# A change to a kernel

A Trainium2 kernel in raw Bass. Each change is traced through the code before it is run; then its result is given, and at the end why.

## The inputs

From the reference program:

~~~python
D_MODEL = 1024
BATCH = 1
SEQ = 1024
DEPTH = 1
CHUNK = 64
GDN_HEADS = 4
GDN_DK = 128
GDN_DV = 128
GDN_CONV = 4
SWA_Q_HEADS = 8
SWA_KV_HEADS = 2
SWA_HEAD_DIM = 64
WINDOW = 128
WIN_CHUNKS = WINDOW // CHUNK
D_MIX = GDN_HEADS * GDN_DV + SWA_Q_HEADS * SWA_HEAD_DIM
GDN_QKV = 2 * GDN_HEADS * GDN_DK + GDN_HEADS * GDN_DV
GDN_Z = GDN_HEADS * GDN_DV
SWA_Q = SWA_Q_HEADS * SWA_HEAD_DIM
SWA_KV = SWA_KV_HEADS * SWA_HEAD_DIM
D_PROJ = GDN_QKV + GDN_Z + 2 * GDN_HEADS + SWA_Q + 2 * SWA_KV
N_GROUPS = 4
EXPERTS_PER_GROUP = 4
N_EXPERTS = N_GROUPS * EXPERTS_PER_GROUP
TOP_K = 2
D_EXPERT = 256
EPS = 1e-6
kernel_name = "hybrid_gdn_swa_sink_hier_moe"
_drawn_inputs = setup_inputs
def setup_inputs(seed: int = 0) -> dict:
    key = jax.random.key(seed)
    ks = jax.random.split(key, 20)
    f32 = jnp.float32
    nrm = lambda k, shape, s: jax.random.normal(k, shape, f32) * s
    dt = jnp.exp(jax.random.uniform(ks[4], (DEPTH, GDN_HEADS), f32, np.log(1e-3), np.log(1e-1)))
    return {
        "x": jax.random.normal(ks[0], (BATCH, SEQ, D_MODEL), f32),
        "attn_norm_g": 1.0 + nrm(ks[1], (DEPTH, D_MODEL), 0.02),
        "w_in": nrm(ks[2], (DEPTH, D_MODEL, D_PROJ), D_MODEL ** -0.5),
        "conv_w": nrm(ks[3], (DEPTH, GDN_CONV, GDN_QKV), GDN_CONV ** -0.5),
        "gdn_a_log": jnp.log(jax.random.uniform(ks[5], (DEPTH, GDN_HEADS), f32, 1.0, 16.0)),
        "gdn_dt_bias": dt + jnp.log(-jnp.expm1(-dt)),
        "gdn_out_norm_g": 1.0 + nrm(ks[6], (DEPTH, GDN_DV), 0.02),
        "swa_q_norm_g": 1.0 + nrm(ks[7], (DEPTH, SWA_HEAD_DIM), 0.02),
        "swa_k_norm_g": 1.0 + nrm(ks[8], (DEPTH, SWA_HEAD_DIM), 0.02),
        "swa_sinks": nrm(ks[9], (DEPTH, SWA_Q_HEADS), 0.5),
        "w_out": nrm(ks[10], (DEPTH, D_MIX, D_MODEL), D_MIX ** -0.5),
        "ffn_norm_g": 1.0 + nrm(ks[11], (DEPTH, D_MODEL), 0.02),
        "w_group": nrm(ks[12], (DEPTH, D_MODEL, N_GROUPS), D_MODEL ** -0.5),
        "b_group": nrm(ks[13], (DEPTH, N_GROUPS), 0.01),
        "w_expert": nrm(ks[14], (DEPTH, D_MODEL, N_EXPERTS), D_MODEL ** -0.5),
        "b_expert": nrm(ks[15], (DEPTH, N_EXPERTS), 0.01),
        "w_gate_up": nrm(ks[16], (DEPTH, N_EXPERTS, D_MODEL, 2 * D_EXPERT), D_MODEL ** -0.5),
        "w_down": nrm(ks[17], (DEPTH, N_EXPERTS, D_EXPERT, D_MODEL), D_EXPERT ** -0.5),
    }
def setup_inputs(seed=0):
    import zlib
    import numpy as np
    out = dict(_drawn_inputs(seed))
    spreads = {}
    factors = {'attn_norm_g': 2.721,
     'gdn_out_norm_g': 13.13,
     'swa_q_norm_g': 8.0,
     'swa_k_norm_g': 8.0,
     'swa_sinks': 8.0,
     'b_group': 64.0,
     'b_expert': 64.0,
     'ffn_norm_g': 8.0}
    for name, (base, spread) in spreads.items():
        noise = np.random.default_rng([zlib.crc32(name.encode()), seed]).standard_normal(out[name].shape)
        drawn = base * np.exp(spread * noise) if base else spread * noise
        out[name] = __import__('jax').numpy.asarray(drawn.astype(out[name].dtype))
    for name, factor in factors.items():
        out[name] = (out[name] * factor).astype(out[name].dtype)
    return out
~~~

## The kernel

This version passes the check below. Parts that the changes do not touch are left out, as marked.

~~~python
from collections import namedtuple
from contextlib import ExitStack
import numpy as np
import concourse.bass as bass
from concourse import mybir
F32 = mybir.dt.float32
I32 = mybir.dt.int32
ALU = mybir.AluOpType
ACT = mybir.ActivationFunctionType
AX_X = mybir.AxisListType.X
P = 128
EPS = 1e-6
D = 1024
T = 1024
NT = T // P
KD = D // P
# ... lines 17 to 33 left out
GROUPS, EPG, NE, DE = 4, 4, 16, 256
# ... lines 35 to 39 left out
RING = 4
# ... lines 41 to 53 left out
def build(nc, x, x_turned, attn_norm_g, w_in, conv_w, a_log, dt_bias, out_norm_g, q_norm_g, k_norm_g, sinks,
          w_out, ffn_norm_g, b_group, b_expert, w_router, w_gate_up, w_down, out, dbg=None):
    with ExitStack() as ctx:
        def sb(name, shape, dt=F32):
            return ctx.enter_context(nc.sbuf_tensor(name, [P] + shape, dt))
        def sems(names, about=""):
            return namedtuple("Signals", names)(*[ctx.enter_context(nc.semaphore(about + n)) for n in names.split()])
        h_mid = nc.dram_tensor("h_mid", [T, D], F32).ap()
        w_sb = sb("w_sb", [KD, DPROJ])
        wo_sb = sb("wo_sb", [KD, D])
# ... lines 64 to 68 left out
        gain1 = sb("gain1", [KD])
        gain2 = sb("gain2", [KD])
# ... lines 71 to 79 left out
        w_rt = sb("w_rt", [KD, QUARTER])
# ... lines 81 to 83 left out
        hT = sb("hT", [KD, P])
        xT = sb("xT", [KD, P])
# ... lines 86 to 93 left out
        kd_vt = sb("kd_vt", [2 * H, P])
        kd, vt = kd_vt[:, 0:H, :], kd_vt[:, H:2 * H, :]
# ... lines 96 to 102 left out
        X = sb("X", [H, P])
# ... lines 104 to 114 left out
        free = w_sb[:, :, :].rearrange("p k n -> p (k n)")
        taken, taken_early = [0], [0]
        def part(*shape, early=False):
            n = int(np.prod(shape))
            whole, used = (xT[:, :, :].rearrange("p k n -> p (k n)"), taken_early) if early else (free, taken)
            a = whole[:, used[0]:used[0] + n]
            used[0] += n
            assert taken[0] <= KD * DPROJ and taken_early[0] <= D
# ... lines 123 to 127 left out
        ring = [(part(KD, 2 * DE), part(DE // P, D)) for _ in range(RING - 1)]
# ... lines 129 to 154 left out
        row_d, gate_d = part(SPILL), part(SPILL)
        none, to_f = part(2 * NE), part(2 * NE)
        slot_rows, half_slots, spill_slots = [part(n).bitcast(I32) for n in (NE, 2 * NE, SPILL)]
        y_mix = sb("y_mix", [D])
        sc = sb("sc", [QH, P])
        pT = sb("pT", [QH, P])
        xr = sc[:, :, :].rearrange("p h n -> p (h n)")
        sc_last = xt[:, :].rearrange("p (h n) -> p h n", n=P)
        def scores(t):
            return sc_last if t == NT - 1 else sc
        def late_banks(t):
            return (pm[0], pm[1]) if t == NT - 2 else (pm[6], pm[7])
        def ya_bank(t):
            return pm[6] if t == NT - 2 else pm[2]
        def halves_turned(t, n):
            return NT - 2 + 2 * (t - NT + 2) + n + 1
        def flat(tile):
            return tile[:, :, :].rearrange("p a b -> p (a b)")
        hg = [flat(qkvT)[:, 0:D], xr, y_mix[:, :]]
        hg_half = [flat(t)[:, n * 512:n * 512 + 512] for t in (XT_qkT, V_S) for n in range(2)]
        hgT = flat(ctmp)[:, 0:D].rearrange("p (k n) -> p k n", n=P)
        hgT_half = [flat(ci)[:, c * 512:c * 512 + 512].rearrange("p (k n) -> p k n", n=P) for c in range(2)]
        h_last = flat(ci)[:, 0:D]
        yo = [tail[:, 0:D], xt[:, :], flat(hT)]
        yo_half = [pqkv[:, n * 512:n * 512 + 512] for n in range(3)] + [flat(kd_vt)[:, 0:512]]
        tnh = flat(X)[:, 0:DE]
# ... lines 181 to 186 stand in the diff
        hot_row = [pqkv[:, u * P:(u + 1) * P] for u in range(12)] + [left[:, u * P:(u + 1) * P] for u in range(4, 8)]
        hot_gate = ([xt[:, u * P:(u + 1) * P] for u in range(8)] + [flat(hT)[:, u * P:(u + 1) * P] for u in range(8)])
        n_gu = KD * 2 * DE
        ring.append((flat(wo_sb)[:, 0:n_gu].rearrange("p (k n) -> p k n", k=KD),
                     flat(wo_sb)[:, n_gu:n_gu + 2 * D].rearrange("p (k n) -> p k n", k=2)))
        yT, hT2, r, o, o2 = pT, pT, vt, X, Y
        pm = [ctx.enter_context(nc.psum_tensor(f"pm{i}", [P, 512], F32)) for i in range(8)]
        def heads(bank, n=P):
            return bank[:, 0:4 * n].rearrange("p (h n) -> p h n", h=4)
        def wide(ap4, n=P):
            return ap4.unsqueeze(2).broadcast_to([P, ap4.shape[1], n])
        L = sems("gain1_loaded consts_loaded masks_made weights_ready dve_consts x_loaded xT_loaded xr_loaded mid_stored")
        half_w_loaded = [ctx.enter_context(nc.semaphore(f"half_w_loaded{c}")) for c in range(2)]
        w_loaded = [ctx.enter_context(nc.semaphore(f"w_loaded{c}")) for c in range(NC_)]
        wo_loaded = ctx.enter_context(nc.semaphore("wo_loaded"))
        F = sems("ssx_ready rstd_ready rstd_spread hT_ready chunk_done chunk_copied halo_ready conv_step"
                 " tap_ready conv_done tanh_ready qkvT_ready swa_squared swa_gained qkn_ready u_ready"
                 " exp_ready ln_ready la_ready tz_ready hz_ready gsz_ready front_step scale_step")
        B = sems("kv_turned q_turned sq_ready vt_ready diff_ready dT_exp"
                 " eg_ready kk_done qk_done aT_ready qkT_ready aTm_ready xT0_ready x0_ready y_done"
                 " y_copied z_done zt_done x_updated xT_updated ks_done r_ready v0_done v_ready o2_done kd_ready s_done s_updated"
                 " o_ready ya_ready swa_turned qT_ready kWin_ready kOld_ready vWin_ready scores_done"
                 " sc_ready p_ready p_turned pT_ready pv_done sums_done g_ready sink_exp yb_ready y_turned yT_ready out_done"
                 " xm_ready ss2_ready hm_ready hm_turned hT2_ready quarters_done quarters_ready logits_done lg_ready back_step late_step")
# ... lines 211 to 217 stand in the diff
        half_moved = [ctx.enter_context(nc.semaphore(f"half_moved{b}")) for b in range(HOUT)]
        w1_loaded, w2_loaded = [[ctx.enter_context(nc.semaphore(f"{n}{b}")) for b in range(RING)]
                                for n in "w1_loaded w2_loaded".split()]
        def uses(p, n):
            return p // n + 1
        def nth(i, c=0):
# ... lines 224 to 229 stand in the diff
            return 4 * i + (2, 3, 4, 1)[part] if i < NE else 2 * NE + 2 * i + part + 1
        def added(i, part):
            if i == NE - 1:
                return 4 * i + part + 1
            return 4 * i + (1, 3, 4, 2)[part] if i < NE else 2 * NE + 2 * i + part + 1
        LEFT, RIGHT, FIRST, SECOND = range(4)
        def down_bank(i, n):
            return pm[0] if i == NE - 1 and n else pm[4]
        block = ctx.enter_context(nc.Block())
        def later(t):
            return not isinstance(t, int) or t > 0
        def run_tiles(start, front, body, late, eng):
            start(0)
            front(0)
            body(0, 1, None, 2)
            for i in range(1, NT - 2):
                body(i, i + 1, i - 1, i + 2)
            body(NT - 2, NT - 1, NT - 3, None)
            body(NT - 1, None, NT - 2, None)
            late(NT - 1)
        @block.sync
        def _(sp):
            sp.dma_start(xt[:, :], x[0, 0:P, :]).then_inc(L.x_loaded, 16)
            sp.dma_start(xT[:, :, :], x_turned[0]).then_inc(L.xT_loaded, 16)
            def load_w(c):
                c0, n = CHUNKS[c]
                k = 0
                if c < 2:
                    k = KD // 2
# ... lines 259 to 270 left out
            def load_x(t):
                if later(t):
                    sp.wait_ge(F.ssx_ready, t)
                    sp.dma_start(xt[:, :], x[0, bass.ts(t, P), :]).then_inc(L.x_loaded, 16)
                    sp.wait_ge(F.hT_ready, 2 * t)
                    sp.dma_start(xT[:, :, :], x_turned[t]).then_inc(L.xT_loaded, 16)
            def load_gate_up(i):
                if i >= RING:
                    sp.wait_ge(M.gu_done, nth(i - RING, 2))
                sp.dma_start(ring[i % RING][0],
                             w_gate_up[0, ORDER[i]].rearrange("(k p) n -> p k n", p=P)).then_inc(w1_loaded[i % RING], 16)
            def load_down(i):
                if i >= RING:
                    sp.wait_ge(M.down_done, product(i - RING, FIRST))
                sp.dma_start(ring[i % RING][1],
# ... lines 286 to 321 left out
            with sp.If(spilled > 2 ** NE - 1):
                sp.wait_ge(R.texp_ready, 1)
                for j in range(SPILL):
                    e = sp.value_load(texp[0:1, j:j + 1], min_val=0, max_val=NE - 1)
                    sp.wait_ge(M.gu_done, nth(NE + j) - 1)
                    sp.dma_start(ring[0][0], w_gate_up[0, bass.ds(e, 1)].rearrange("o (k p) n -> p (o k) n", p=P)
                                 ).then_inc(w1_loaded[0], 16)
                    sp.wait_ge(M.down_done, product(NE + j, LEFT) - 1)
                    sp.dma_start(ring[0][1], w_down[0, bass.ds(e, 1)].rearrange("o (k p) n -> p (o k) n", p=P)
# ... lines 331 to 334 left out
        def _(pe):
            def mm(o_, l_, r_, start=True, stop=True):
                return pe.matmul(o_, lhsT=l_, rhs=r_, start=start, stop=stop, skip_group_check=True)
            def turn(o_, in_):
                return pe.transpose(o_, in_, ident[:, :])
            def keep_busy(bank, n):
                for _ in range(n):
                    mm(bank[:, :], ident[:, :], ident[:, None, :].broadcast_to([P, 4, P]))
# ... lines 343 to 347 left out
            def project(t, c, ks=range(KD)):
                c0, n = CHUNKS[c]
                if ks[0] == 0:
                    if c < 2:
                        pe.wait_ge(F.hT_ready, 2 * t + 1 + c)
# ... lines 353 to 358 left out
                if c < 2 and t == 0:
                    for k0 in (0, KD // 2):
                        if k0:
                            pe.wait_ge(w_loaded[c], 16)
                            pe.wait_ge(F.hT_ready, 2)
                        for h in range(H):
                            for k in range(k0, k0 + KD // 2):
                                ins = mm(pm[FIRST_BANKS[c][h]][:, 0:P], w_sb[:, k, c0 + h * P:c0 + (h + 1) * P],
                                         hT[:, k, :], k == 0, k == KD - 1)
                elif c < 3:
                    for h in range(H):
                        for k in ks:
                            if c == h == 0 and k == KD // 2:
                                pe.wait_ge(F.hT_ready, 2 * t + 2)
                            ins = mm(pm[BANK[c]][:, h * P:(h + 1) * P], w_sb[:, k, c0 + h * P:c0 + (h + 1) * P], hT[:, k, :],
                                     k == 0, k == KD - 1)
                else:
                    for k in ks:
                        ins = mm(pm[BANK[c]][:, 0:n], hT[:, k, :], w_sb[:, k, c0:c0 + n], k == 0, k == KD - 1)
                if ks[-1] == KD - 1:
# ... lines 379 to 388 left out
            def turn_y(t):
                pe.wait_ge(B.ya_ready, t + 1)
                pe.wait_ge(B.yb_ready, t + 1)
                for k in range(KD):
                    ins = turn(pm[6 + k // 4][:, (k % 4) * P:(k % 4 + 1) * P], y_mix[:, k * P:(k + 1) * P])
                ins.then_inc(B.y_turned, 1)
            def out_half(t, n, ks=range(KD), first=0, last=KD - 1):
# ... lines 396 to 399 left out
            def turn_xm(t):
                for n in range(2):
                    pe.wait_ge(B.xm_ready, 2 * t + n + 1)
                    for k in range(4):
                        ins = turn(late_banks(t)[n][:, k * P:(k + 1) * P], xr[:, (4 * n + k) * P:(4 * n + k + 1) * P])
                    ins.then_inc(B.hm_turned, 1)
            def logits(t):
                for k in range(KD):
# ... lines 408 to 428 left out
            def turn_kv(t):
# ... lines 430 to 435 left out
                for h in range(H):
                    turn(pm[2][:, h * P:(h + 1) * P], qkvT[:, H + h, :])
                for h in range(H):
                    ins = turn(pm[3][:, h * P:(h + 1) * P], qkvT[:, 2 * H + h, :])
# ... lines 440 to 445 left out
            def turn_g(t):
                pe.wait_ge(B.g_ready, t + 1)
                for h in range(H):
                    ins = turn(pm[5][:, h * P:(h + 1) * P], bs[:, 12 + h:13 + h].broadcast_to([P, P]))
                ins.then_inc(B.sums_done, 1)
            def window_rows(t):
                pe.wait_ge(B.yb_ready, t + 1)
                for k in range(4, KD):
                    ins = turn(pm[7][:, (k % 4) * P:(k % 4 + 1) * P], y_mix[:, k * P:(k + 1) * P])
# ... lines 455 to 458 left out
                out_half(t, 0, range(4, KD), 4, 3)
                if t == NT - 2:
# ... lines 461 to 464 left out
                    out_half(t, 1, range(6, KD), 4, 3)
                else:
                    out_half(t, 1, range(4, KD), 4, 3)
                pe.wait_ge(B.ya_ready, t + 1)
                for k in range(4):
                    ins = turn(ya_bank(t)[:, k * P:(k + 1) * P], y_mix[:, k * P:(k + 1) * P])
# ... lines 471 to 480 left out
            def body(t, nx, pv, nn):
# ... lines 482 to 485 left out
                def ahead(c, ks=range(KD)):
# ... lines 487 to 502 left out
                if pv is not None and nx is not None:
# ... lines 504 to 506 left out
                    out_half(pv, 0, range(3, KD))
# ... lines 508 to 534 left out
                for l in range(n):
# ... lines 536 to 564 left out
                    elif l == 2:
# ... lines 566 to 568 left out
                        for g in range(GRP):
                            turn(pm[6][:, g * P:(g + 1) * P],
                                 qkn[:, KVH * g:KVH * g + KVH, :].rearrange("p h d -> p (h d)"))
                        turn(pm[7][:, 0:P], qkn[:, QH:QH + KVH, :].rearrange("p h d -> p (h d)")).then_inc(B.swa_turned, 1)
                        pe.wait_ge(B.r_ready, t + 1)
                        for h in range(H):
                            ins = turn(pm[4][:, h * P:(h + 1) * P], qkvT[:, h, :])
                        ins.then_inc(B.q_turned, 1)
                    elif l == 3:
                        ahead(3, range(4, KD))
                        ahead(4, range(0, 2))
                    elif l == 4:
                        ahead(4, range(2, KD))
                    elif l == 5:
                        pe.wait_ge(B.p_ready, t + 1)
                        for h in range(QH):
                            ins = turn(pm[6 + h // 4][:, (h % 4) * P:(h % 4 + 1) * P], scores(t)[:, h, :])
# ... lines 586 to 637 left out
                ahead(5, range(4, KD))
# ... lines 639 to 691 left out
            def nothing(bank):
                return pe.transpose(bank[LO, 0:CH], eye[LO, :], ident[LO, LO])
            def if_filled(i, c, bank, products, signal):
                e = ORDER[i]
                with pe.If((spilled, thirds)[c] % 2 ** (e + 1) > 2 ** e - 1):
                    products().then_inc(signal, 1)
                with pe.Else():
                    nothing(bank).then_inc(signal, 1)
            def if_filled_both(i, banks, free, products, signal):
                e = ORDER[i]
                free(0)
                with pe.If(spilled % 2 ** (e + 1) > 2 ** e - 1):
                    products(0).then_inc(signal, 1)
                    free(1)
                    with pe.If(thirds % 2 ** (e + 1) > 2 ** e - 1):
                        products(1).then_inc(signal, 1)
                    with pe.Else():
                        nothing(banks[1]).then_inc(signal, 1)
                with pe.Else():
                    nothing(banks[0]).then_inc(signal, 2)
            def weights(i):
                return (0, NE // RING + i - NE) if i >= NE else (i % RING, i // RING)
            def turn_rows(i):
                pe.wait_ge(gathered[i % IN], 16 * uses(i, IN))
                if i == NE:
                    pe.wait_ge(M.y_ready, added(i - 1, RIGHT))
                if i:
                    pe.wait_ge(M.hT_ready, rows_copied(i, 0) - 2)
                for k in range(KD):
                    ins = turn(pm[k // 4][:, (k % 4) * P:(k % 4 + 1) * P], hg[i % IN][:, k * P:(k + 1) * P])
                ins.then_inc(M.turned, 1)
            def turn_halves(i):
                def products(c):
                    u = 2 * i + c
                    pe.wait_ge(half_gathered[u % HIN], 16 * uses(u, HIN))
                    for k in range(4):
                        ins = turn(pm[c][:, k * P:(k + 1) * P], hg_half[u % HIN][:, k * P:(k + 1) * P])
                    return ins
                if_filled_both(i, pm[0:2], lambda c: None, products, M.turned)
            def gate_up(i):
                w, n = weights(i)
                bank = pm[2 + i % 2]
# ... lines 734 to 752 stand in the diff
                            ins = mm(pm[6 + c][half, :], hgT_half[c][:, k, half], ring[w][0][:, 4 * d + k, :], k == 0, k == 3)
                    return ins
# ... lines 755 to 771 stand in the diff
                    pe.wait_ge(M.y_ready, added(i, LEFT))
                for k in range(DE // P):
                    ins = mm(down_bank(i, n)[:, :], gluT[i % 2][:, k, :], ring[w][1][:, k, n * 512:(n + 1) * 512], k == 0, k == 1)
                ins.then_inc(M.down_done, 1)
            def down_half(i, c):
# ... lines 777 to 783 stand in the diff
                    pe.wait_ge(R.table_ready, 1)
                def products():
                    for k in range(DE // P):
                        for n, half in enumerate(HALVES):
                            ins = mm(bank[half, :], gluT_half[c][:, k, :], ring[w][1][:, k, n * 512:(n + 1) * 512], k == 0, k == 1)
                    return ins
                if_filled(i, c, bank, products, M.down_done)
            keep_busy(pm[3], 1)
            turn_rows(0)
            keep_busy(pm[3], 1)
            for i in range(NE + 1):
                if i < NE:
                    gate_up(i)
                if i < NE:
                    turn_halves(i)
                if i == 0:
                    sum_gates()
                if i == NE:
                    down(i - 1, 0)
                    down(i - 1, 1)
                    down_half(i - 1, 0)
                    down_half(i - 1, 1)
                    continue
                if i:
                    down_half(i - 1, 1)
                    down(i - 1, 0)
                gate_up_halves(i)
                if i == 0:
# ... lines 812 to 817 stand in the diff
                combine(i)
            with pe.If(spilled > 2 ** NE - 1):
# ... lines 820 to 825 stand in the diff
        def _(act):
            def square_x(t):
                act.wait_ge(L.x_loaded, 16 * t + 16)
                act.activation(pT[:, :, :], xt[:, :].rearrange("p (k n) -> p k n", n=P), ACT.Square,
                               accum_out=fs[:, 0:1]).then_inc(F.ssx_ready, 1)
            def copy_chunk(t, c):
                c0, n = CHUNKS[c]
                act.wait_ge(F.chunk_done, 6 * t + c + 1)
                if c < 3:
                    if c == 0:
                        act.wait_ge(F.halo_ready, t + 1)
                    if t == 0 and c < 2:
                        for h in range(H):
                            ins = act.activation(ci[:, H * c + h, HALO:HALO + P], pm[FIRST_BANKS[c][h]][:, 0:P], ACT.Copy)
                    else:
                        ins = act.activation(ci[:, H * c:H * c + H, HALO:HALO + P], heads(pm[BANK[c]]), ACT.Copy)
                    ins.then_inc(F.chunk_copied, 1)
                    return
                if c == 3 and later(t):
                    act.wait_ge(F.gsz_ready, t)
                    act.wait_ge(F.qkn_ready, t)
                    act.wait_ge(F.la_ready, t)
                    act.wait_ge(B.vWin_ready, t)
                act.activation(tail[:, c0 - 3 * HP:c0 - 3 * HP + n], pm[BANK[c]][:, 0:n], ACT.Copy).then_inc(F.chunk_copied, 1)
            def first_tap(t):
                for i in range(3 * H):
                    ins = act.activation(cv[:, i, :], ci[:, i, 0:P], ACT.Copy, scale=cw[:, 0, i:i + 1])
# ... lines 853 to 870 left out
            def silu(t):
                act.wait_ge(F.conv_done, t + 1)
                act.activation(ctmp[:, :, :], cv[:, :, :], ACT.Tanh).then_inc(F.tanh_ready, 1)
            def sum_squares(turned, to):
                for h in range(H):
                    ins = act.activation(ctmp[:, 2 * H + h, :], turned[:, h * P:(h + 1) * P], ACT.Square,
# ... lines 877 to 894 left out
            def copy_yT(t):
                act.wait_ge(B.y_turned, t + 1)
                act.activation(yT[:, 0:4, :], heads(pm[6]), ACT.Copy)
                act.activation(yT[:, 4:8, :], heads(pm[7]), ACT.Copy).then_inc(B.yT_ready, 1)
# ... lines 899 to 901 left out
            def copy_quarters(t):
                act.wait_ge(B.quarters_done, t + 1)
                act.activation(lg_sums[:, :], late_banks(t)[0][:, 0:P], ACT.Copy).then_inc(B.quarters_ready, 1)
            def copy_yb(t):
                act.wait_ge(B.y_turned, halves_turned(t, 0))
                act.activation(yT[:, 4:8, :], heads(pm[7]), ACT.Copy).then_inc(B.yT_ready, 1)
            def copy_ya(t):
                act.wait_ge(B.y_turned, halves_turned(t, 1))
                act.activation(yT[:, 0:4, :], heads(ya_bank(t)), ACT.Copy).then_inc(B.yT_ready, 1)
            def late(t):
                copy_yb(t)
                act.wait_ge(B.back_step, LAST_ROOTS)
                act.activation(h_last, xr, ACT.Copy, scale=fs[:, 46:47]).then_inc(B.hm_ready, 1)
# ... lines 915 to 918 left out
                act.activation(y_mix[:, :], xr, ACT.Copy, scale=bs[:, 89:90]).then_inc(B.hm_ready, 1)
            def body(t, nx, pv, nn):
# ... lines 921 to 928 left out
                act.activation(vt[:, :, :], heads(pm[3]), ACT.Copy).then_inc(B.vt_ready, 1)
# ... lines 930 to 939 left out
                for l in range(len(LEVELS)):
                    act.wait_ge(B.y_done, 6 * t + l + 1)
                    rows_ = HI if l == len(LEVELS) - 1 else slice(0, P)
                    act.activation(Yd[rows_], heads(pm[3], CH)[rows_], ACT.Copy).then_inc(B.y_copied, 1)
# ... lines 944 to 948 left out
                    if l == 2:
                        act.wait_ge(B.swa_turned, t + 1)
                        act.activation(qT[:, :, :], heads(pm[6]), ACT.Copy).then_inc(B.qT_ready, 1)
                        act.wait_ge(B.kOld_ready, t + 1)
                        act.activation(kWin[:, 0:3:2, :], pm[7][:, 0:P].rearrange("p (a b) -> p a b", a=2),
                                       ACT.Copy).then_inc(B.kWin_ready, 1)
# ... lines 955 to 971 left out
                act.activation(pT[:, 0:4, :], heads(pm[6]), ACT.Copy)
                act.activation(pT[:, 4:8, :], heads(pm[7]), ACT.Copy).then_inc(B.pT_ready, 1)
# ... lines 974 to 980 left out
                if nx is None:
# ... lines 982 to 984 left out
                    act.activation(rank.rearrange("p t e -> p (t e)"), pm[1][:, 0:AHEAD * NE],
                                   ACT.Copy).then_inc(A.rank_ready, 1)
# ... lines 987 to 994 left out
                        (g_out, out_norm_g.broadcast_to([P, P])),
                        (dtb, dt_bias.broadcast_to([P, H])),
                        (sink, sinks.broadcast_to([P, QH])),
                        (gqk[:, 0:DH], q_norm_g.broadcast_to([P, DH])),
                        (gqk[:, DH:2 * DH], k_norm_g.broadcast_to([P, DH])),
                        (gain2[:, :], ffn_norm_g),
                        (b_rt[:, 0:GROUPS], b_group.broadcast_to([P, GROUPS])),
                        (b_rt[:, GROUPS:NL], b_expert.broadcast_to([P, NE])),
                        (w_rt[:, :, :], w_router)):
                    act.dma_start(dst, src).then_inc(L.consts_loaded, 16)
            def start(t):
                act.dma_start(gain1[:, :], attn_norm_g).then_inc(L.gain1_loaded, 16)
                square_x(t)
                load_consts()
            def gate_hot(u):
                act.activation(hot_gate[u], hot_row[u], ACT.Copy,
                               scale=gate_by_row[:, u // NT, u % NT:u % NT + 1]).then_inc(R.gate_hots, 1)
            run_tiles(start, front, body, late, act)
            act.wait_ge(A.hots, TOPK * AHEAD + 1)
            for u in EARLY_HOTS:
                gate_hot(u)
            act.wait_ge(R.exp_in, 1)
            act.activation(ex[:, AHEAD:NT, :], ex[:, AHEAD:NT, :], ACT.Exp).then_inc(R.exp_out, 1)
            act.wait_ge(R.hots, len(LATE_HOTS) + 1)
            for u in LATE_HOTS:
                gate_hot(u)
# ... lines 1021 to 1037 stand in the diff
            for i in range(NE):
# ... lines 1039 to 1049 stand in the diff
                count = [0]
                def step(ins):
                    count[0] += 1
                    ins.then_inc(sem, 1)
                    v.wait_ge(sem, per * t + more + count[0])
                return step, count
            def rsqrt(step, y, a, tmp, src, scale, plus=None):
                if plus is None:
                    step(v.tensor_scalar(a, src, scale, EPS, ALU.mult, ALU.add))
                else:
                    step(v.scalar_tensor_tensor(a, src, scale, plus, ALU.mult, ALU.add))
                roots(step, y, a, tmp)
            def roots(step, y, a, tmp):
                step(v.tensor_scalar(y.bitcast(I32), a.bitcast(I32), 1, None, ALU.logical_shift_right))
                step(v.tensor_scalar(y.bitcast(I32), y.bitcast(I32), -1, RSQRT_MAGIC, ALU.mult, ALU.add))
                for _i in range(3):
                    step(v.tensor_tensor(tmp, y, y, ALU.mult))
                    step(v.scalar_tensor_tensor(tmp, tmp, -0.5, a, ALU.mult, ALU.mult))
                    step(v.scalar_tensor_tensor(y, tmp, 1.5, y, ALU.add, ALU.mult))
            def rsqrt_one(step, y, a, tmp, src, scale):
                step(v.tensor_scalar(a, src, scale, EPS, ALU.mult, ALU.add))
                step(v.tensor_scalar(y.bitcast(I32), a.bitcast(I32), 1, None, ALU.logical_shift_right))
                step(v.tensor_scalar(y.bitcast(I32), y.bitcast(I32), -1, RSQRT_MAGIC, ALU.mult, ALU.add))
                for c in (1, -2):
                    step(v.scalar_tensor_tensor(tmp, y, a, y, ALU.mult, ALU.mult))
                    step(v.scalar_tensor_tensor(y, tmp, -3.0 * c * c, y, ALU.add, ALU.mult))
                c = 16
# ... lines 1077 to 1160 left out
            class Front:
# ... lines 1162 to 1177 left out
                def copy_hT(self):
# ... lines 1179 to 1182 left out
                    for b in range(2):
                        v.tensor_tensor(hT[:, 4 * b:4 * b + 4, :], xT[:, 4 * b:4 * b + 4, :],
                                        pm[2][:, 0:P].unsqueeze(1).broadcast_to([P, 4, P]), ALU.mult).then_inc(F.hT_ready, 1)
# ... lines 1186 to 1224 left out
                def silu(self):
                    v.wait_ge(F.tanh_ready, self.t + 1)
# ... lines 1227 to 1517 left out
            def copy_rows(i):
                v.wait_ge(M.turned, nth(i))
                if i:
                    v.wait_ge(M.gu_done, nth(i - 1))
                for n in range(2):
                    v.tensor_tensor(hgT[:, 4 * n:4 * n + 4, :], heads(pm[n]), wide(gain2[:, 4 * n:4 * n + 4]),
                                    ALU.mult).then_inc(M.hT_ready, 1)
# ... lines 1525 to 1560 left out
                tt(past, spill_to.unsqueeze(1).broadcast_to([P, SPILL, NE]), over_last(iota_f[:, 0:SPILL], NE), ALU.is_le)
                step(v.tensor_reduce(texp_f, past, AX_X, ALU.add))
                step(v.tensor_scalar(base_f, texp_f, float(NE - 1), None, ALU.min))
                v.tensor_copy(texp, base_f).then_inc(R.texp_ready, 1)
                v.wait_ge(R.texp_ready, 1)
                tt(past, past, spill_to.unsqueeze(1).broadcast_to([P, SPILL, NE]), ALU.mult)
                step(v.tensor_reduce(base_f, past, AX_X, ALU.max))
                tt(comb_f, iota_f[:, 2:SPILL + 2], base_f, ALU.subtract)
                step(v.scalar_tensor_tensor(comb_f, comb_f, float(NE), texp_f, ALU.mult, ALU.add))
                step(v.tensor_scalar(texp_f, texp_f, NE - 0.5, 1000.0, ALU.is_gt, ALU.mult))
                tt(comb_f, comb_f, texp_f, ALU.add)
                for j in range(0, SPILL, 4):
                    n = min(4, SPILL - j)
                    tt(sel_eq[:, 0:n, :], iota_f.unsqueeze(1).broadcast_to([P, n, P]), over_last(comb_f[:, j:j + n], P),
                       ALU.is_equal)
                    for src, dst in ((0, row_d), (1, gate_d)):
                        tt(sel_in[:, 0:n, :], sel_eq[:, 0:n, :], table[:, src:src + 1, :].broadcast_to([P, n, P]), ALU.mult)
                        step(v.tensor_reduce(dst[:, j:j + n], sel_in[:, 0:n, :], AX_X, ALU.add))
                rows_of(row_d, SPILL, spill_slots).then_inc(R.spill_ready, 1)
            by_half = gain2.rearrange("p (d k) -> p k d", d=2).unsqueeze(3).broadcast_to([P, 4, 2, CH])
            def copy_half(i, c):
                v.wait_ge(M.turned, nth(i, c + 1))
                if i:
                    v.wait_ge(M.gu_done, nth(i - 1, c + 1))
                v.tensor_tensor(hgT_half[c].rearrange("p k (d n) -> p k d n", d=2),
                                heads(pm[c]).rearrange("p k (d n) -> p k d n", d=2), by_half,
                                ALU.mult).then_inc(M.hT_ready, 1)
# ... lines 1588 to 1599 stand in the diff
                    v.wait_ge(M.down_done, product(i - 1, FIRST + c))
                t = tnh_half[c]
# ... lines 1602 to 1608 stand in the diff
                v.wait_ge(y_moved[i % OUT], 32 * uses(i, OUT) - 16)
                v.wait_ge(M.down_done, product(i, n))
                v.scalar_tensor_tensor(y, down_bank(i, n)[:, :], gate, y, ALU.mult, ALU.add).then_inc(M.y_ready, 1)
            def add_half(i, c):
                u, e = 2 * i + c, NE * c + ORDER[i]
                v.wait_ge(half_moved[u % HOUT], 32 * uses(u, HOUT) - 16)
                v.wait_ge(M.down_done, product(i, FIRST + c))
                bank = (pm[5], pm[2 + i % 2])[c]
                v.scalar_tensor_tensor(yo_half[u % HOUT], bank[:, :], gate_h[:, e:e + 1], yo_half[u % HOUT], ALU.mult,
                                       ALU.add).then_inc(M.y_ready, 1)
            spilled = v.value_load(full[0:1, 0:1], min_val=0, max_val=2 ** (NE + 1) - 1)
            for i in range(NE + 1):
                if i < NE:
                    copy_half(i, 0)
                    copy_half(i, 1)
                if i == 0:
                    v.wait_ge(R.gates_summed, 1)
                    v.tensor_copy(table[:, 1, :], pm[5][:, 0:P]).then_inc(R.table_ready, 1)
                    v.wait_ge(R.gates_summed, 2)
                    v.tensor_copy(gate_h, pm[5][:, P:P + 2 * NE]).then_inc(R.table_ready, 1)
                if i == NE - 1:
                    swiglu(i)
                if i == NE:
                    add_out(i - 1, 0)
                    add_out(i - 1, 1)
                    add_half(i - 1, 0)
                    add_half(i - 1, 1)
                    continue
                if i:
                    add_out(i - 1, 0)
                    add_half(i - 1, 1)
                if i + 1 < NE:
                    copy_rows(i + 1)
                if i:
                    add_out(i - 1, 1)
                    add_half(i - 1, 0)
                if i < NE:
                    if i < NE - 1:
                        swiglu(i)
                    half_swiglu(i, 0)
                    half_swiglu(i, 1)
            with v.If(spilled > 2 ** NE - 1):
                spill_rows()
                for i in range(NE, NE + SPILL):
                    copy_rows(i)
                    swiglu(i)
                    add_out(i, 0)
                    add_out(i, 1)
        @block.gpsimd
        def _(g):
            made = ctx.enter_context(nc.semaphore("pool_made"))
            count = [0]
            def step(ins):
                count[0] += 1
                ins.then_inc(made, 1)
                g.wait_ge(made, count[0])
            def select(m, pattern, base, cm, op=ALU.is_ge, fill=0.0):
                step(g.affine_select(out=m, in_=m, pattern=pattern, compare_op=op, fill=fill, base=base,
                                     channel_multiplier=cm))
            step(g.memset(ones[:, :], 1.0))
            step(g.memset(ident[:, :], 0.0))
            g.affine_select(out=ident[:, :], in_=ident[:, :], pattern=[[-1, P]], compare_op=ALU.not_equal, fill=1.0,
                            base=0, channel_multiplier=1).then_inc(L.masks_made, 1)
            g.wait_ge(L.masks_made, 1)
            step(g.memset(upper[:, :], 1.0))
            select(upper[:, :], [[1, P]], 0, -1)
            step(g.memset(XT[:, :, :], 0.0))
            for n, s_ in enumerate([1] + LEVELS[:-1]):
                step(g.memset(full_mask, 1.0))
                m = full_mask.rearrange("p (b r) -> p b r", r=2 * s_)
# ... lines 1679 to 1718 left out
            def body(t, nx, pv, nn):
# ... lines 1720 to 1731 left out
                if t == NT - 2:
                    g.wait_ge(F.hT_ready, 2 * NT)
# ... lines 1734 to 1765 left out
            def gather(i):
                if i >= IN:
                    g.wait_ge(gathered[i % IN], 16 * uses(i - IN, IN))
                    g.wait_ge(M.turned, nth(i - IN))
                g.indirect_dma_start(hg[i % IN], None, h_mid, slots(i),
                                     bounds_check=T - 1, oob_is_err=False).then_inc(gathered[i % IN], 16)
            def gather_half(i, c):
                u = 2 * i + c
                if u >= HIN:
                    g.wait_ge(half_gathered[u % HIN], 16 * uses(u - HIN, HIN))
                    g.wait_ge(M.turned, nth(i - HIN // 2, c + 1))
# ... lines 1777 to 1795 left out
            def scatter(i):
                g.wait_ge(M.y_ready, added(i, RIGHT))
                g.indirect_dma_start(out[0], slots(i), yo[i % OUT], None,
                                     bounds_check=T - 1, oob_is_err=False).then_inc(y_moved[i % OUT], 16)
            def scatter_half(i, c):
                u = 2 * i + c
                g.wait_ge(M.y_ready, added(i, FIRST + c))
# ... lines 1803 to 1841 left out
def laid_out(inputs):
    by_row = {"x_turned": np.asarray(inputs["x"])[0].reshape(NT, P, KD, P).transpose(0, 3, 2, 1)}
    for name in ("attn_norm_g", "ffn_norm_g"):
        by_row[name] = np.asarray(inputs[name]).reshape(KD, P).T
    by_row["conv_w"] = np.asarray(inputs["conv_w"]).reshape(KW * 3 * H, P).T
    routes = np.concatenate([np.asarray(inputs["w_group"]), np.asarray(inputs["w_expert"])], axis=2)
    by_row["w_router"] = np.pad(routes.reshape(KD, P, NL).transpose(1, 0, 2), ((0, 0), (0, 0), (0, QUARTER - NL)))
# ... lines 1849 to 1862 left out
~~~

## The check

Each version is built for the chip and then run in the instruction-level simulator with its race detector on. The run must end, and the outputs must be finite and agree with the reference within bounds. A version can fail by a data race, a semaphore race, a deadlock, NaN or inf, wrong values, a read of memory that it has not written, or a refusal by the build. The simulator fills memory that was never written with NaN and refuses most reads of bytes that still belong to an earlier tile.

## Change 1, to the kernel above

~~~diff
--- before.py
+++ after.py
@@ -181,6 +181,7 @@
         tnh_half = [flat(X)[:, DE + c * P:DE + c * P + P] for c in range(2)]
         gluT = [Y[:, 2 * b:2 * b + 2, :] for b in range(2)]
         gluT_half = [flat(ctmp)[:, D + c * P:D + c * P + P].rearrange("p (k n) -> p k n", n=CH) for c in range(2)]
+        glu = flat(kd_vt)[:, 512:512 + DE]
         sums = [flat(gsz), qkn[:, 0:8, :].rearrange("p h n -> p (h n)")]
         sel_eq, sel_in = [flat(t)[:, 0:4 * P].rearrange("p (j n) -> p j n", j=4) for t in (V, S)]
         hot_mod = [more[:, u * P:(u + 1) * P] for u in range(8)] + [flat(ci)[:, u * P:(u + 1) * P] for u in range(8, 12)] + [left[:, u * P:(u + 1) * P] for u in range(4)]
@@ -211,7 +212,7 @@
         R = sems("iotas route_step exp_in exp_out picks counts hots gate_hots rows_summed gates_summed rows_ready halves_ready"
                  " table_ready ready texp_ready spill_ready", "route_")
         A = sems("exp_in exp_out picks ranked rank_ready hots", "ahead_")
-        M = sems("turned hT_ready gu_done summed combined tanh_ready glu_step gluT_ready down_done y_ready", "slots_")
+        M = sems("turned hT_ready gu_done banks_copied rearranged tanh_ready glu_step glu_ready down_done y_ready", "slots_")
         gathered = [ctx.enter_context(nc.semaphore(f"gathered{b}")) for b in range(IN)]
         half_gathered = [ctx.enter_context(nc.semaphore(f"half_gathered{b}")) for b in range(HIN)]
         y_moved = [ctx.enter_context(nc.semaphore(f"y_moved{b}")) for b in range(OUT)]
@@ -224,6 +225,8 @@
             return 3 * i + c + 1 if i < NE else 2 * NE + i + 1
         def rows_copied(i, c=0):
             return 4 * i + c + 2 if i < NE else 2 * NE + 2 * i + 2
+        def bank_copied(i):
+            return 3 * i + 3 if i < NE else 2 * NE + i + 1
         def product(i, part):
             if i == NE - 1:
                 return 4 * i + part + 1
@@ -734,19 +737,22 @@
                 pe.wait_ge(w1_loaded[w], 16 * n + 16)
                 pe.wait_ge(M.hT_ready, rows_copied(i))
                 if i > 1:
-                    pe.wait_ge(M.gluT_ready, nth(i - 2))
+                    pe.wait_ge(M.banks_copied, bank_copied(i - 2))
                     pe.wait_ge(M.y_ready, added(min(i, NE + 1) - 2, SECOND))
-                for c in range(2 * DE // P):
-                    for k in range(KD):
-                        ins = mm(bank[:, c * P:(c + 1) * P], ring[w][0][:, k, c * P:(c + 1) * P], hgT[:, k, :],
-                                 k == 0, k == KD - 1)
+                for k in range(KD):
+                    ins = mm(bank[:, :], hgT[:, k, :], ring[w][0][:, k, :], k == 0, k == KD - 1)
                 ins.then_inc(M.gu_done, 1)
+            def turn_glu(i):
+                pe.wait_ge(M.glu_ready, nth(i))
+                for k in range(DE // P):
+                    ins = turn(pm[2 + i % 2][:, k * P:(k + 1) * P], glu[:, k * P:(k + 1) * P])
+                ins.then_inc(M.rearranged, 1)
             def gate_up_halves(i):
                 w, n = weights(i)
                 def free(c):
                     pe.wait_ge(M.hT_ready, rows_copied(i, c + 1))
                     if i:
-                        pe.wait_ge(M.gluT_ready, nth(i - 1, c + 1))
+                        pe.wait_ge(M.glu_ready, nth(i - 1, c + 1))
                 def products(c):
                     for k in range(4):
                         for d, half in enumerate(HALVES):
@@ -755,17 +761,17 @@
                 if_filled_both(i, pm[6:8], free, products, M.gu_done)
             def combine(i):
                 def free(c):
-                    pe.wait_ge(M.summed, 2 * i + c + 1)
+                    pe.wait_ge(M.banks_copied, 3 * i + c + 1)
                 def products(c):
                     for k in range(4):
                         ins = mm(pm[6 + c][:, k * CH:(k + 1) * CH], sums[c][:, k * P:(k + 1) * P], eye[:, :])
                     return ins
-                if_filled_both(i, pm[6:8], free, products, M.combined)
+                if_filled_both(i, pm[6:8], free, products, M.rearranged)
             def down(i, n):
                 w, m = weights(i)
                 if n == 0:
                     pe.wait_ge(w2_loaded[w], 16 * m + 16)
-                    pe.wait_ge(M.gluT_ready, nth(i))
+                    pe.wait_ge(M.banks_copied, bank_copied(i))
                     if i:
                         pe.wait_ge(M.y_ready, added(i - 1, RIGHT))
                 elif i != NE - 1:
@@ -777,7 +783,9 @@
                 w, m = weights(i)
                 bank = (pm[5], pm[2 + i % 2])[c]
                 pe.wait_ge(w2_loaded[w], 16 * m + 16)
-                pe.wait_ge(M.gluT_ready, nth(i, c + 1))
+                pe.wait_ge(M.glu_ready, nth(i, c + 1))
+                if c == 1:
+                    pe.wait_ge(M.banks_copied, bank_copied(i))
                 if i and c == 0:
                     pe.wait_ge(M.y_ready, added(i - 1, FIRST))
                 if i == 0 and c == 0:
@@ -812,6 +820,7 @@
                     sum_half_gates()
                 if i + 1 < NE:
                     turn_rows(i + 1)
+                turn_glu(i)
                 if i:
                     down(i - 1, 1)
                     down_half(i - 1, 0)
@@ -820,6 +829,7 @@
                 for i in range(NE, NE + SPILL):
                     turn_rows(i)
                     gate_up(i)
+                    turn_glu(i)
                     down(i, 0)
                     down(i, 1)
         @block.scalar
@@ -1021,17 +1031,23 @@
             def gate_tanh(i):
                 act.wait_ge(M.gu_done, nth(i))
                 if i:
-                    act.wait_ge(M.gluT_ready, nth(i - 1))
+                    act.wait_ge(M.glu_ready, nth(i - 1))
                 act.activation(tnh, pm[2 + i % 2][:, 0:DE], ACT.Tanh, scale=0.5).then_inc(M.tanh_ready, 1)
+            def copy_glu(i):
+                act.wait_ge(M.rearranged, nth(i))
+                if i > 1:
+                    act.wait_ge(M.down_done, product(i - 2, RIGHT))
+                act.activation(gluT[i % 2].rearrange("p k n -> p (k n)"), pm[2 + i % 2][:, 0:DE],
+                               ACT.Copy).then_inc(M.banks_copied, 1)
             def copy_sums(i, c):
                 act.wait_ge(M.gu_done, nth(i, c + 1))
                 if i:
-                    act.wait_ge(M.combined, 2 * i + c - 1)
-                act.activation(sums[c], pm[6 + c][:, :], ACT.Copy).then_inc(M.summed, 1)
+                    act.wait_ge(M.rearranged, nth(i - 1, c + 1))
+                act.activation(sums[c], pm[6 + c][:, :], ACT.Copy).then_inc(M.banks_copied, 1)
             def half_tanh(i, c):
-                act.wait_ge(M.combined, 2 * i + c + 1)
+                act.wait_ge(M.rearranged, nth(i, c + 1))
                 if i:
-                    act.wait_ge(M.gluT_ready, nth(i - 1, c + 1))
+                    act.wait_ge(M.glu_ready, nth(i - 1, c + 1))
                 act.activation(tnh_half[c], pm[6 + c][:, 0:P], ACT.Tanh, scale=0.5).then_inc(M.tanh_ready, 1)
             act.wait_ge(R.ready, 1)
             spilled = act.value_load(full[0:1, 0:1], min_val=0, max_val=2 ** (NE + 1) - 1)
@@ -1039,11 +1055,13 @@
                 gate_tanh(i)
                 for c in range(2):
                     copy_sums(i, c)
+                copy_glu(i)
                 for c in range(2):
                     half_tanh(i, c)
             with act.If(spilled > 2 ** NE - 1):
                 for i in range(NE, NE + SPILL):
                     gate_tanh(i)
+                    copy_glu(i)
         @block.vector
         def _(v):
             def stepper(sem, t, per, more=0):
@@ -1588,12 +1606,11 @@
             def swiglu(i):
                 bank = pm[2 + i % 2]
                 v.wait_ge(M.tanh_ready, nth(i))
-                if i > 1:
-                    v.wait_ge(M.down_done, product(i - 2, RIGHT))
+                if i:
+                    v.wait_ge(M.rearranged, nth(i - 1))
                 v.scalar_tensor_tensor(tnh, tnh, 1.0, bank[:, 0:DE], ALU.add, ALU.mult).then_inc(M.glu_step, 1)
                 v.wait_ge(M.glu_step, nth(i))
-                v.scalar_tensor_tensor(gluT[i % 2].rearrange("p k n -> p (k n)"), tnh, 0.5, bank[:, DE:2 * DE], ALU.mult,
-                                       ALU.mult).then_inc(M.gluT_ready, 1)
+                v.scalar_tensor_tensor(glu, tnh, 0.5, bank[:, DE:2 * DE], ALU.mult, ALU.mult).then_inc(M.glu_ready, 1)
             def half_swiglu(i, c):
                 v.wait_ge(M.tanh_ready, nth(i, c + 1))
                 if i:
@@ -1602,7 +1619,7 @@
                 v.scalar_tensor_tensor(t, t, 1.0, pm[6 + c][:, 0:P], ALU.add, ALU.mult).then_inc(M.glu_step, 1)
                 v.wait_ge(M.glu_step, nth(i, c + 1))
                 v.scalar_tensor_tensor(gluT_half[c].rearrange("p k n -> p (k n)"), t, 0.5, pm[6 + c][:, P:2 * P], ALU.mult,
-                                       ALU.mult).then_inc(M.gluT_ready, 1)
+                                       ALU.mult).then_inc(M.glu_ready, 1)
             def add_out(i, n):
                 y = yo[i % OUT][:, n * 512:n * 512 + 512]
                 gate = table[:, 1, ORDER[i]:ORDER[i] + 1] if i < NE else gate_d[:, i - NE:i - NE + 1]
~~~

### Trace

1. The diff, hunk by hunk.
- Buffers: adds `glu = flat(kd_vt)[:, 512:512 + DE]`, columns 512 to 767 of `kd_vt`, in its `vt` half.
- Semaphores: `summed`, `combined` and `gluT_ready` go; `banks_copied`, `rearranged` and `glu_ready` come.
- Counting: adds `bank_copied(i)`, which is 3i+3 for i < NE.
- `gate_up`: 8 matmuls of 512 columns into `pm[2 + i % 2]`, with `hgT` now stationary; its bank-free wait becomes `banks_copied`.
- New `turn_glu`: two transposes of `glu` into columns 0 to 255 of the same bank, incrementing `rearranged`.
- `gate_up_halves`, `combine`, `down` and `down_half`: waits renamed, and `down_half` gains one for c == 1.
- PE loop: `turn_glu(i)` is placed after `turn_rows(i + 1)` and before `down(i - 1, 1)`. It is also in the spill loop.
- ACT: new `copy_glu`, which copies the turned bank to `gluT[i % 2]`, between `copy_sums` and `half_tanh`.
- Vector: `swiglu` writes `glu` and waits on `rearranged`; `half_swiglu` increments `glu_ready`.

2. Do shapes and operands hold? `mm(bank[:, :], hgT[:, k, :], ring[w][0][:, k, :], ...)` has a 128x128 stationary operand and a 128x512 moving one. The output is 512 fp32 columns, exactly one 2 KiB bank, and the Trainium skill's PSUM page allows one matmul output up to one bank. The result holds slots on partitions, gate in columns 0 to 255 and up in 256 to 511. `swiglu` reads `bank[:, 0:DE]` and `bank[:, DE:2 * DE]`, which matches. Two 128x128 transposes then give [hidden, slot], the layout that `gluT[i % 2][:, k, :]` needs as `lhsT` in `down`. The algebra is right.

3. Does `glu` overlap a live buffer of this phase? `yo_half[3]` is `flat(kd_vt)[:, 0:512]`, and `glu` begins at 512. `vt` and `r` hold the same bytes in the tile loop, which precedes the experts. Other users of `kd_vt` may stand in omitted lines, so nothing further is decided here.

4. Do the new counts match their issue order?
- `rearranged`: PE issues `turn_glu(i)`, then `combine(i)` with two increments on either branch. For i = 0 that gives 1, 2, 3; for i = 1 it gives 4, 5, 6. `nth(i)` and `nth(i, c + 1)` are 3i+1 and 3i+c+2, which match.
- `banks_copied`: ACT issues `copy_sums(i, 0)`, `copy_sums(i, 1)`, `copy_glu(i)`. Those are 3i+1, 3i+2, 3i+3, agreeing with `3 * i + c + 1` and `bank_copied(i)`.
- `glu_ready`: Vector issues `swiglu(i)` and then the two halves: 3i+1, 3i+2, 3i+3.
- In the spill, i = NE gives 2·16+16+1 = 49 after 48 for all three. The numbering is consistent.

5. Can trip i = 0 finish its blocks? PE issues `gate_up(0)`, `turn_halves(0)`, `sum_gates()`, `gate_up_halves(0)`, `turn_rows(1)`, then `turn_glu(0)`, waiting for `glu_ready >= 1`. In Vector's trip 0 the `if i:` parts are skipped: it runs `copy_half(0, 0)`, `copy_half(0, 1)`, the table copies, `copy_rows(1)` and `swiglu(0)`. `swiglu(0)` needs only `tanh_ready >= 1`, which ACT gives after `gu_done >= 1`. `copy_rows(1)` needs the turn that PE issues before `turn_glu(0)`. So `glu_ready` reaches 1, `turn_glu(0)` runs and `combine(0)` follows. Trip 0 has no cycle among these lines.

6. Trip i = 1 on PE. The order is `gate_up(1)`, `turn_halves(1)`, `down_half(0, 1)`, `down(0, 0)`, `gate_up_halves(1)`, `turn_rows(2)`, `turn_glu(1)`, `down(0, 1)`, `down_half(0, 0)`, `combine(1)`. `product(0, part)` is `(2, 3, 4, 1)[part]`: SECOND is 1, LEFT 2, RIGHT 3, FIRST 4. When PE reaches `turn_glu(1)`, only `down_half(0, 1)` and `down(0, 0)` have incremented `down_done`, so its value can be at most 2. `turn_glu(1)` then waits: `pe.wait_ge(M.glu_ready, nth(i))`, that is `glu_ready >= 4`.

7. Who raises `glu_ready` to 4? Trip 0 raises it to at most 3: `swiglu(0)` and two half products. The fourth increment belongs to `swiglu(1)`. Vector's trip 1 is `copy_half(1, 0)`, `copy_half(1, 1)`, `add_out(0, 0)`, `add_half(0, 1)`, `copy_rows(2)`, then
`if i: add_out(i - 1, 1); add_half(i - 1, 0)`, and only then `if i < NE - 1: swiglu(i)`. `add_out(0, 1)` holds `v.wait_ge(M.down_done, product(i, n))` with n = 1, so `down_done >= 3`.

8. Does anything release that wait? The third `down_done` increment is `down(0, 1)`, which PE issues after `turn_glu(1)`. So PE waits for `swiglu(1)`, Vector waits in `add_out(0, 1)` for `down(0, 1)`, and neither can advance. The waits sit in each engine's own instruction stream, so a later instruction cannot pass them; TensorE's reordering, by the skill's TensorE page, only pulls weight loads ahead. `down_done` is incremented only in `down` and `down_half`, both on PE. Neither branch of `if_filled` alters the count, so routing cannot avoid it.

9. Was this cycle in the version before? There PE ran `down(0, 1)` straight after `turn_rows(2)`, and `gluT_ready` for trip 1 was first awaited on PE after `down(0, 1)` and `down_half(0, 0)`. The last trip has `swiglu(NE - 1)` moved ahead of the adds, which would avoid the cycle there, but trips 1 to 14 keep `swiglu` behind them.

10. Remaining places, briefly. `copy_glu(1)` waits for `rearranged >= 4`, so ACT also stops behind `turn_glu(1)`. Reuse of `glu` is covered: `swiglu(i)` waits for `rearranged >= nth(i - 1)`, and the transposes' read of `glu` is complete by then. Reuse of `gluT` is covered by `product(i - 2, RIGHT)` in `copy_glu`. `turn_glu` overwrites the gate columns only after `swiglu` has read them. No data race or semaphore race comes before the stop in the printed lines.

11. Weighing: the cycle `turn_glu(1)` → `swiglu(1)` → `add_out(0, 1)` → `down(0, 1)` → `turn_glu(1)` is certain on every schedule and is reached in the second expert trip. The arithmetic and counts are otherwise sound. The forecast is a deadlock.

Verdict before the run: it deadlocks (chance of passing: 3 in 100).

### Result

The version deadlocked.

~~~text
DeadlockException: Deadlock detected!
simulate(): machine quiescent with 19 timeline(s) still parked — deadlock:
  Core 0: PE waits for DVE, DVE waits for PE.
  The program has branches, so an instruction said to be still to come may never run.
  Core 0: PE is stuck at I-4066 (Matmult, kernel.py:342): slots_glu_ready (Sem230) is 3 and must be >= 4. DVE I-10322 (TensorScalarPtr, kernel.py:1613) would add 1, but comes 5 instructions after I-10314, where DVE is stuck; 56 more instructions would add to it.
  Core 0: DVE is stuck at I-10314 (TensorScalarPtr, kernel.py:1628): slots_down_done (Sem231) is 2 and must be >= 3. PE I-4070 (Matmult, kernel.py:340) would add 1, but comes 3 instructions after I-4066, where PE is stuck; 116 more instructions would add to it.
  Core 0: SP is stuck at I-154 (DMACopy, kernel.py:288): slots_down_done (Sem231) is 2 and m
~~~

## Trying a fix

Steps 6 to 8 found it: PE I-4066 holds `slots_glu_ready` at 3 for 4 while DVE I-10314 holds `slots_down_done` at 2 for 3. The cut SP line also shows 2. `turn_glu(i)` must follow the down products that precede `swiglu(i)`, yet precede `combine(i)`.

~~~diff
--- before.py
+++ after.py
@@ -821,8 +821,8 @@
                 if i + 1 < NE:
                     turn_rows(i + 1)
-                turn_glu(i)
                 if i:
                     down(i - 1, 1)
                     down_half(i - 1, 0)
+                turn_glu(i)
                 combine(i)
             with pe.If(spilled > 2 ** NE - 1):
~~~

`add_out(i - 1, 1)` and `add_half(i - 1, 0)` now get their products before PE waits for `swiglu(i)`, so the cycle is open. `turn_glu(i)` still precedes `combine(i)`, which keeps every `rearranged` count, and `down_done` keeps its order. The down products use `pm[4]` and `pm[5]`, not the bank of `glu`. The spill loop was already in order. What remains is a use of the `kd_vt` columns in left-out lines, which the deadlock may have hidden; a pass is likely. Chance of passing: 88 in 100.

The patched version passed the check.

The run confirms that `turn_glu(i)` after the two down products ends the stall and that nothing behind it fails in the check; it was not run on a chip. The patch cures the fault. The "must" in the cause is too strong: `swiglu(i)` moved ahead of `add_out(i - 1, 1)` on DVE would also do, as `swiglu(NE - 1)` stands. PE gives up issuing the turn ahead of those products, even in that last trip.

## Why change 1 failed

The rule that decides the case is that a wait holds back every later instruction in its engine's stream, so two engines stop for good when each waits for an increment that the other issues later.

Before the change `swiglu(i)` wrote `gluT` itself and PE had no `turn_glu`, so `down(i - 1, 1)` followed `turn_rows(i + 1)` directly. The Trainium skill's page on debugging hangs lists an unsatisfiable set of semaphore waits as a cause, so a chip would hang too (not run).

The trace in hindsight. The forecast was right. Steps 6 to 8 decided it and hold. Step 9 correctly says that trips 1 to 14 keep `swiglu` behind the adds. Step 5's list for PE leaves out `sum_half_gates()`, which stands between `gate_up_halves(0)` and `turn_rows(1)`; the verdict does not rest on it. Step 3 left open whether omitted lines use `kd_vt`; the failing run stopped in trip 1 and does not settle that, but the patched version keeps `glu` there and passed. Step 2's layout and step 10's reuse waits are likewise borne out only by the patched version.

To carry over. When a change inserts a cross-engine round trip into a software-pipelined loop, list each engine's waits in issue order for every kind of trip (the first, a middle and the last), and check that the producer of the new wait does not stand behind a wait on work issued after it.
